# A change to a kernel

A Trainium2 kernel in raw Bass. Each change is traced through the code before it is run; then its result is given, and at the end why.

## The inputs

From the reference program:

~~~python
D_MODEL = 1024
BATCH = 1
SEQ = 512
DEPTH = 1
GRID_W = 64
HEAD_DIM = 64
A_HEADS = D_MODEL // (2 * HEAD_DIM)
A_KV_HEADS = A_HEADS // 4
A_WINDOW = 128
A_BLOCK = 128
B_HEADS = D_MODEL // (2 * HEAD_DIM)
B_KH_MAX = 8
B_KW = 16
D_FF = 4 * D_MODEL
EPS = 1e-6
A_WIDTH = A_HEADS * HEAD_DIM
A_KV_WIDTH = A_KV_HEADS * HEAD_DIM
B_WIDTH = B_HEADS * HEAD_DIM
IN_WIDTH = A_WIDTH + 2 * A_KV_WIDTH + 3 * B_WIDTH + 2 * D_MODEL
DEPTH_2 = 2
N_Q_HEADS = 8
N_KV_HEADS = 2
GQA_GROUP = N_Q_HEADS // N_KV_HEADS
ATTN_WIDTH = N_Q_HEADS * HEAD_DIM
KV_WIDTH = N_KV_HEADS * HEAD_DIM
N_CONV_GROUPS = 8
CONV_WIDTH = N_CONV_GROUPS * HEAD_DIM
MIX_WIDTH = ATTN_WIDTH + CONV_WIDTH
CONV_K = 3
WINDOW = 128
BLOCK = 128
D_FF_2 = 2816
NORM_EPS = 1e-6
Q_END = ATTN_WIDTH
K_END = Q_END + KV_WIDTH
V_END = K_END + KV_WIDTH
CB_END = V_END + CONV_WIDTH
CC_END = CB_END + CONV_WIDTH
CH_END = CC_END + CONV_WIDTH
IN_WIDTH_2 = CH_END
_drawn_inputs = setup_inputs
def setup_inputs(seed=0):
    out = dict(first_inputs(seed))
    for name, value in second_inputs(seed + 1).items():
        if name != "x":
            out[name + "_2"] = value
    return out
def setup_inputs(seed=0):
    import zlib
    import numpy as np
    out = dict(_drawn_inputs(seed))
    spreads = {}
    factors = {'norm_mix': 5.75,
     'b_gate': 21.407,
     'sink': 8.0,
     'rpb': 4.143,
     'attn_sink_2': 3.43,
     'norm_mlp': 6.297}
    for name, (base, spread) in spreads.items():
        noise = np.random.default_rng([zlib.crc32(name.encode()), seed]).standard_normal(out[name].shape)
        drawn = base * np.exp(spread * noise) if base else spread * noise
        out[name] = __import__('jax').numpy.asarray(drawn.astype(out[name].dtype))
    for name, factor in factors.items():
        out[name] = (out[name] * factor).astype(out[name].dtype)
    return out
~~~

## The kernel

This version passes the check below. Parts that the changes do not touch are left out, as marked.

~~~python
from contextlib import ExitStack
from dataclasses import dataclass
import numpy as np
from concourse import mybir
F32 = mybir.dt.float32
F32R = mybir.dt.float32r
ALU = mybir.AluOpType
ACT = mybir.ActivationFunctionType
AX_X = mybir.AxisListType.X
P = 128
TOKENS = 512
D_MODEL = 1024
HEAD = 64
HEADS = 8
KV_HEADS = 2
GROUP = HEADS // KV_HEADS
BLOCK = 128
BLOCKS = TOKENS // BLOCK
KT = D_MODEL // P
FF_RING = 8
FF1_TILES = 4096 // P
FF2_TILES = 2816 // P
LAYERS_2 = 2
EPS = 1e-6
SCALE = HEAD ** -0.5
MASKED = 1e30
UNIT = KT * P
UNITS_HELD = 3
Z_RING = 5
WARMING = 11
GRID_W = 64
GRID_R = TOKENS // GRID_W
WIN_W = 16
BLOCK_C = BLOCK // GRID_R
SPAN_C = 2 * BLOCK_C
REL_C = 31
REL_PAD = (BLOCK_C - 1 + SPAN_C) * GRID_R
REL_ROWS = GRID_R * HEADS
FINAL = 8
TURNS = KT * BLOCKS
SPLIT_SUMS = (1, 3, 4, 5, 6, 7)
HALF = TOKENS // 2
HALF_K = KT // 2
SLOT = HALF_K * P
CHUNKS_FF = {FF1_TILES: (4,) * 8, FF2_TILES: (2, 4, 4, 4, 4, 4)}
MLP_STAGES = (1, 2, 4, 5, 7)
SPLIT_AFTER = 7
B11, T1, T2, T4, B22, T3, B21 = range(7)
B12 = T2
PARTS = {"first": (B11, 2), "last": (B22, 2), "mixed": (T2, 2), "b21": (B21, 1)}
PLAIN_PARTS = {"plain_a": (B11, 2), "plain_b": (B22, 2)}
PARTS.update(PLAIN_PARTS)
PLAIN_SLOT = ((B11, B21), (B12, B22))
PART_OF = {B11: "first", T1: "first", B22: "last", T3: "last", T2: "mixed", T4: "mixed", B21: "b21"}
PRODUCTS = {"P1": (B11, "a11", "x"), "P2": (B21, "a12", "y"), "P3": (B22, "s4", "x"), "P4": (T4, "a22", "z"),
            "P5": (T1, "s1", "x"), "P6": (T2, "s2", "x"), "P7": (T3, "s3", "z")}
STEADY = ("P1", "P7", "P6", "P4", "P5", "P2", "P3")
LEAD = 2
COPY_AFTER = {"P1": "p1", "P6": "u1", "P5": "u3"}
COPY_BEFORE = {"P6": "p1", "P5": "u1", "P3": "u3"}
HALF_BLOCK = BLOCK // 2
WINDOW_1 = [(max(0, i - 1) * BLOCK, (min(BLOCKS, i + 2) - max(0, i - 1)) * BLOCK) for i in range(BLOCKS)]
WINDOW_2 = [(max(0, i - 1) * BLOCK, (i + 1 - max(0, i - 1)) * BLOCK) for i in range(BLOCKS)]
WINDOW_B = [(0, BLOCK + HALF_BLOCK)] + [(i * BLOCK - HALF_BLOCK, 2 * BLOCK) for i in (1, 2)] + \
           [((BLOCKS - 1) * BLOCK - HALF_BLOCK, BLOCK + HALF_BLOCK)]
CHUNKS_VB = [(0, HALF_BLOCK)] + [(j * BLOCK - HALF_BLOCK, BLOCK) for j in range(1, BLOCKS)] + \
            [(TOKENS - HALF_BLOCK, HALF_BLOCK)]
def whole_chunks(windows):
    return [[(s // BLOCK + c, c * BLOCK, slice(0, BLOCK)) for c in range(n // BLOCK)] for s, n in windows]
def shifted_chunks():
    def rows(c):
        return slice(0, HALF_BLOCK) if c == 0 else slice(HALF_BLOCK, BLOCK) if c == BLOCKS else slice(0, BLOCK)
    return [[(i, 0, rows(i)), ((i + 1) % BLOCKS, CHUNKS_VB[i][1] - rows(i + 1).start, rows(i + 1))] for i in range(BLOCKS)]
KEYS = {"a": WINDOW_1, "b": WINDOW_B, "c0": WINDOW_2, "c1": WINDOW_2}
CHUNKS = {"a": whole_chunks(WINDOW_1), "c0": whole_chunks(WINDOW_2), "c1": whole_chunks(WINDOW_2),
          "b": shifted_chunks()}
SINK = {"a": 0, "b": None, "c0": 1, "c1": 2}
GROUPED = ("a", "c0", "c1")
PACE = {"a": (2, 4, 6), "c0": (2, 4, 6), "c1": (2, 4, 6)}
BUFFERS = {"a": 1, "b": 1, "c0": 2, "c1": 2}
MIX_NORM = {"a": 0, "c0": 3, "c1": 6}
GAIN = {0: 0, 1: 1, 3: 4, 4: 5, 5: 6, 6: 7, 7: 8}
class Signal:
    def __init__(self, handle, step=1):
        self.s, self.step, self.value, self.at = handle, step, 0, {}
    def will(self, key):
        assert key not in self.at, key
        self.value += self.step
        self.at[key] = self.value
    def __getitem__(self, key):
        return self.at[key]
class Once:
    def __init__(self, engine):
        self.e, self.had = engine, {}
    def wait_ge(self, semaphore, value):
        if value > self.had.get(semaphore.name, 0):
            self.had[semaphore.name] = value
            self.e.wait_ge(semaphore, value)
# ... lines 99 to 108 left out
class Group:
    stage: int
    kind: str
    pair: int
    order: tuple
    plain: bool
class Plan:
    SIGNALS = {
        "fetch": (), "split_first": ("first_hi", "first_lo"), "split_v": ("w_hi", "w_lo_v"), "split_hi": ("w_hi",), "split_rest": ("w_lo_v",), "split_g": ("w_hi", "w_minus"), "k_step": (), "k_last": (),
        "h_tile": ("h_hi", "h_lo"), "gain_product": ("gain_product",),
        "square_first": ("squared",), "square_zero": ("squared", "square_sum"), "square": ("squared", "square_sum"), "square_last": ("squared",),
        "scaled_first": ("scaled_squared",), "scaled": ("scaled_squared", "scaled_sum"),
        "norm": ("norm_summed", "rooted", "rms_inv"),
        "sum_split": ("sum_hi", "sum_lo"), "norm_sum": ("norm_summed",), "norm_root": ("rooted",), "norm_inv": ("rms_inv",),
        "norm_twice": ("norm_summed", "scaled_summed", "mean_part", "mean_mixed", "rooted", "rms_inv"),
        "norm_first": ("first_rooted", "rms_first"), "rescale": ("rescaled",),
        "stack": ("stacked_hi",), "stack_lo": ("stacked_lo",), "v_evac": (), "v_turn": ("turned", "v_copied"),
        "project": ("project_hi",), "project_lo": ("project_lo",),
        "gate": ("gated",), "merge_a": (), "merge_b": ("merged", "mg_hi", "mg_lo"), "residual": (),
        "p_step": (), "p_last": ("p_mm",), "s_step": (), "s_last": ("s_mm",), "s_copy": ("s_copied",), "s_c22": ("s_c22",), "s_sum": ("s_summed",),
# ... lines 129 to 144 left out
    OF_SINKS = ("sink_shift", "row_total")
    def __init__(self, signals, units):
        self.sig, self.units, self.jobs = signals, units, []
# ... lines 148 to 153 left out
        self.turns, self.values, self.scores, self.groups, self.chunks = [], [], [], {}, {}
        self.slot, self.beside = 0, []
        self.current, self.ready_results, self.pending_norm = 0, [], None
        self.filling, self.waiting, self.quota, self.quota_over, self.filled = [], [], 0, 1, None
        self.h_last, self.x_result, self.phase_result = {}, {}, {}
    def add(self, job, key=(), r=None, z=None):
        self.jobs.append((job, key, r, z))
        for name in self.SIGNALS[job]:
            if name not in self.OF_SINKS or SINK[key[0]] is not None:
                self.sig[name].will(key)
        if r is not None and job not in ("k_step", "k_last"):
            self.sig["evacuated"].will(r)
    def value(self, name, key):
        return self.sig[name].s, self.sig[name].at[key]
    def later(self, slots, job, *key):
        self.beside.append((self.slot + slots, job, key))
        self.beside.sort(key=lambda step: step[0])
    def next_slot(self):
        while self.beside and self.beside[0][0] <= self.slot:
            self.run(*self.beside.pop(0)[1:])
        self.slot += 1
    def finish_beside(self):
        while self.beside:
            self.run(*self.beside.pop(0)[1:])
    def run(self, job, key):
        if job == "split":
            self.split(*key)
            return
        if job == "norm_first":
            self.add(job, (), None, self.z("rms_first", ()))
            return
        if job in ("sum_split", "split_rest") or job.startswith("s_") and len(key) == 1:
            key = key[0]
        if job == "norm_root":
            self.add(job, key[0], None, self.z("rms_inv", key[0]))
            return
        if job == "norm_inv":
            self.add(job, key[0])
            self.add("neg_rms", key[0])
            return
        if job == "norm_sum":
            self.values.append(("rooted", *key))
            key = key[0]
        if job in ("turn", "turn_out", "v_turn", "turn_totals"):
# ... lines 198 to 234 left out
    def z(self, name, key):
        self.z_uses.append((name, key))
        return len(self.z_uses) - 1
    def z_free(self, j):
        name, key = self.z_uses[j - Z_RING]
        return self.value(name, key)
# ... lines 241 to 255 left out
    def next_unit(self, r, slots=1):
        u = self.current
        self.unit_result[u] = r
        self.current += 1
        if u + UNITS_HELD < len(self.units):
            self.add("fetch", u + UNITS_HELD)
            self.later(slots, "split", u + UNITS_HELD)
    def result(self, unit, k_tiles, columns, source, bank=None):
        r = len(self.results)
        if bank is None:
            bank = (r if r < UNITS_HELD else r - 1) % 3
        self.results.append(Result(unit, k_tiles, columns, source, bank, self.banks.get(bank)))
        self.banks[bank] = r
        return r
    def steps(self, r, ks, slots=True):
        for k in ks:
            last = k == self.results[r].k_tiles - 1
            self.add("k_last" if last else "k_step", k, r)
            if last:
                self.sig["mm_done"].will(r)
            elif slots:
                self.next_slot()
    def dense(self, k_tiles, columns, source, closes_unit=True, bank=None, slots=1):
        r = self.result(self.current, k_tiles, columns, source, bank)
        self.steps(r, range(k_tiles))
        if closes_unit:
            self.next_unit(r, slots)
        self.next_slot()
        return r
    def dense_pair(self, k_tiles, source):
        pair = [self.result(self.current + n, k_tiles, 0, source) for n in range(2)]
        for r in pair:
            self.steps(r, range(k_tiles - 2))
        for r in pair:
            self.steps(r, [k_tiles - 2, k_tiles - 1])
            self.next_unit(r, 0)
            self.next_slot()
        return pair
    def dense_h(self, s):
        if self.ready_results:
            return self.ready_results.pop(0)
        r = self.dense(KT, 0, ("h", s), slots=0 if self.pending_norm is not None else 4 if s in MIX_NORM.values() else 1)
        self.h_last[s] = ("mm_done", r)
        if self.pending_norm is not None:
            self.norm(self.pending_norm)
            self.pending_norm = None
        return r
    def dense_first(self):
        results = [self.result(u, KT, 0, ("h", 0)) for u in range(UNITS_HELD)]
        for k in range(KT):
            self.add("h_tile", (0, k))
            self.add("split_first", k)
        for k in range(KT):
            self.square(0, k)
        for k in range(KT // 2):
            for r in results:
                self.steps(r, [k], slots=False)
        for r in results:
            self.steps(r, range(KT // 2, KT), slots=False)
            if r == results[-1]:
                self.norm(0)
# ... lines 317 to 334 left out
            self.add("norm", s, None, self.z("rms_inv", s))
            return
        self.values.append(("first_rooted", ()))
        self.add("norm_twice", s, None, (self.z("rooted", s), self.z("rms_inv", s)))
        self.add("neg_rms", s)
        self.later(12, "norm_first")
        for m in range(KT):
            self.later(16 + 4 * m, "rescale", m)
    def square(self, s, m):
        if m == 0:
            self.add("square_first", (s, m))
        else:
            self.add("square" if s > 0 else "square_zero", (s, m), None, self.z("square_sum", (s, m)))
    def norm_tile(self, s, m):
        self.add("h_tile", (s, m))
        self.square(s, m)
        if s in MLP_STAGES and m == 1:
            self.mix(s, 0, 4)
        if m == KT - 1 and s in SPLIT_SUMS:
            self.later(4, "sum_split", s)
        if s == 2:
            if m == 0:
                self.add("scaled_first", (s, m))
            else:
                self.add("scaled", (s, m), None, self.z("scaled_sum", (s, m)))
    def mix(self, s, j, slots):
        self.later(slots, "mix_full", s, j)
        self.later(slots + 2, "mix", s, j)
        self.later(slots + 5, "mix_hi", s, j)
        self.later(slots + 7, "mix_lo", s, j)
    def output_norm_tile(self, m):
        if m < KT - 1:
            self.square(FINAL, m)
            self.add("output_gain", (FINAL, m))
        else:
            self.add("square_last", (FINAL, m), None, self.z("norm_summed", FINAL))
            self.add("output_gain_last", (FINAL, m))
        if m == KT - 2:
            self.add("warm_root")
    def stack(self, s, what):
        r = self.dense_h(s)
        self.add("stack", (s, what), r, self.z("stacked_lo", (s, what)))
        self.later(2, "stack_lo", s, what)
    def project_v(self, s, t, first):
        r = self.dense_h(s)
        self.add("v_evac", (s, t), r, self.z("turned", (s, t)))
        self.later(first, "v_turn", s, t)
    def project(self, s, what, t):
        r = self.dense_h(s)
        self.add("project", (what, t), r, self.z("project_lo", (what, t)))
        self.later(4 if what == "kb" else 2, "project_lo", what, t)
    def qkv_gqa(self, s, after_v):
        self.stack(s, "k")
        self.project_v(s, None, after_v)
        for t in range(4):
            self.stack(s, t)
            if s == 0 and t == 1:
                self.add("split_rest", 2 * UNITS_HELD - 1)
# ... lines 393 to 405 left out
    def out_projection(self, source, s):
        self.block_first[s] = len(self.results)
        self.split_job = "split_late"
        n = self.begin_block(s)
        for m in range(KT):
            self.residual(m, self.dense(KT, 0, source, slots=6))
            if m < 2:
                self.load("a", n + m)
                self.load("b", n + m)
            elif m == 2:
                self.prepare_ahead(0)
            self.norm_tile(s, m)
    def residual(self, m, r):
        self.add("residual", m, r)
        self.results[r].x_before = self.x_result.get(m)
        self.x_result[m] = r
# ... lines 422 to 470 left out
    def load(self, part, n):
        if n < self.block_end:
            self.add(f"s_load_{part}", n)
    def prepare(self, n, slots=8):
        assert n == self.prepared
        self.prepared += 1
        if self.sg[n].plain:
            steps = ((0, "s_hi", (n, "plain_a")), (2, "s_hi", (n, "plain_b")), (2, "s_lo", (n, "plain_a")), (4, "s_lo", (n, "plain_b")))
        else:
            steps = ((0, "s_t13", (n,)), (1, "s_t2", (n,)), (1, "s_hi", (n, "first")), (2, "s_t4", (n,)),
                     (2, "s_hi", (n, "last")), (3, "s_lo", (n, "first")), (4, "s_hi", (n, "mixed")), (5, "s_lo", (n, "last")),
                     (6, "s_hi", (n, "b21")), (7, "s_lo", (n, "mixed")), (9, "s_lo", (n, "b21")))
        for after, job, key in steps:
            self.later(slots + after, job, *key)
# ... lines 485 to 556 left out
    def grouped(self):
        if self.waiting:
            self.filling += self.waiting
            self.waiting = []
            self.quota = -(-len(self.filling) // self.quota_over)
# ... lines 562 to 624 left out
    def prepare_ahead(self, slots):
        while self.prepared <= self.groups_done + 1 and self.prepared < self.block_end:
            self.prepare(self.prepared, slots)
            slots += 14
    def hidden_free(self, s, t):
        return self.phase_result[s] if t < FF_RING else self.chunk_last[s, t - FF_RING]
# ... lines 631 to 643 left out
def half(n):
    return slice(HEAD * n, HEAD * n + HEAD)
def block(i):
    return slice(i * BLOCK, (i + 1) * BLOCK)
def by_column(ap):
    return ap.rearrange("p (r c) -> p c r", r=GRID_R)
def column_major(ap):
    return ap.rearrange("p (c r) -> p c r", r=GRID_R)
def place(name, h):
    return h if name == "b" else 2 * (h % GROUP) + h // GROUP
def value_head(name, h):
    return h if name == "b" else h // GROUP
def two_blocks(nc, dram, out):
    stack = ExitStack()
    with stack:
        def sbuf(name, shape, dt=F32, on=stack):
            return on.enter_context(nc.sbuf_tensor(name, shape, dt))
        def signal(name, step=1):
            return Signal(stack.enter_context(nc.semaphore(name)), step)
# ... lines 663 to 669 left out
        gain_product = sbuf("gain_product", [P, KT])
# ... lines 671 to 681 left out
        h_hi = sbuf("h_hi", [P, KT, TOKENS], F32R)
        h_lo = sbuf("h_lo", [P, KT, TOKENS], F32R)
# ... lines 684 to 688 left out
        square_sum = sbuf("square_sum", [P, TOKENS])
# ... lines 690 to 706 left out
            part_b = sbuf("part_b", [P, TOKENS], F32, on)
            scaled_sum = sbuf("scaled_sum", [P, TOKENS], F32, on)
            h_mixed = sbuf("h_mixed", [P, 4, HALF], F32, on)
            with ExitStack() as raw_part:
                slot_raw = sbuf("slot_raw", [P, 2, 7, SLOT], F32, raw_part)
            slot_lo = sbuf("slot_lo", [P, 2, 7, SLOT], F32R, on)
        sbuf("under_w_lo", [P, UNITS_HELD * UNIT * 4], mybir.dt.uint8)
        with ExitStack() as on:
            sbuf("to_sum_lo", [P, 24 * TOKENS * 4], mybir.dt.uint8, on)
            sum_lo = sbuf("sum_lo", [P, TOKENS], F32R, on)
            sbuf("to_sum_hi", [P, 18 * TOKENS * 4], mybir.dt.uint8, on)
            sum_hi = sbuf("sum_hi", [P, TOKENS], F32R, on)
        with ExitStack() as on:
            x_gained = sbuf("x_gained", [P, KT, TOKENS], F32, on)
            sbuf("to_output", [P, 36 * TOKENS * 4], mybir.dt.uint8, on)
            output = sbuf("output", [P, KT, TOKENS], F32, on)
        with ExitStack() as on:
            qa = sbuf("qa", [P, HEADS, TOKENS], F32R, on)
            qb = sbuf("qb", [P, HEADS, TOKENS], F32R, on)
# ... lines 726 to 766 left out
        bank = [stack.enter_context(nc.psum_tensor(f"bank{i}", [P, TOKENS], F32)) for i in range(8)]
        dense_bank, score_bank, turn_bank, value_bank = bank[0:4], bank[3:5], bank[5:7], bank[7]
        names = dict.fromkeys(name for of in Plan.SIGNALS.values() for name in of)
        signals = {name: signal(name) for name in [*names, "mm_done", "evacuated", "ones_set", "ones_r_set", "eps_set", "rel_cleared", "piece_turned", "output_by_dve", "output_by_act"]}
        landed = [signal(f"w_landed{i}", 16) for i in range(UNITS_HELD)]
        first_landed = [signal(f"first_landed{q}", 16) for q in range(KT)]
        x_landed = [signal(f"x_landed{m}", 16) for m in range(KT)]
        x_back = [signal(f"x_back{m}", 16) for m in range(KT)]
        in_landed = {name: signal(f"{name}_landed", 16) for name in
                     ("gains", "identity", "far_1", "sinks", "gate_bias", "conv_w", "far_2", "rel", "bias")}
        signals["rel_kept"] = signal("rel_kept", 16)
        for i in range(UNITS_HELD):
            signals[f"w_added{i}"] = signal(f"w_added{i}", 16)
        out_stored = signal("out_stored", 16)
        a_landed, b_landed = ([signal(f"s_{name}_landed{n}", 16) for n in range(2)] for name in ("a", "b"))
        kb_twice = signal("kb_twice", 16)
        units = plan_units(dram)
        plan = Plan(signals, units)
        jobs = plan.all()
        done = plan.value
        signals["rel_kept"].will(())
        queries = {"a": qa, "c0": q2, "c1": q2}
        keys_hi = {"a": ka_hi, "c0": k2_hi, "c1": k2_hi}
# ... lines 790 to 796 left out
        def unit_lo(u):
            return raw_lo[u % UNITS_HELD] if u in plan.lo_in_place else w_lo[u % UNITS_HELD]
        def span_of(t, n, name):
            first, count = PARTS[name]
            if name in PLAIN_PARTS:
                return t[:, n % 2, first:first + 2 * count - 1:2, :]
            return t[:, n % 2, first:first + count, :].rearrange("p a n -> p (a n)")
        def group_source(n):
            group = plan.sg[n]
            if group.kind == "relu":
                return dram["w_up"][group.pair]
            ffn = "ffn1" if group.stage in (2, 5) else "ffn2"
            return dram[f"{ffn}_{'wg' if group.kind == 'gate' else 'wu'}"][0 if group.stage < 5 else 1, group.pair]
        def strassen_before(g):
            return max((n for n in range(g) if not plan.sg[n].plain), default=None)
        def zs_of(g):
            return z[plan.sz1[g] % Z_RING], z[plan.sz2[g] % Z_RING]
        def mixed_operand(s, what, k):
            if what == "a11":
                return h_hi[:, 2 * k, first_half], h_lo[:, 2 * k, first_half], ("h_lo", (s, 2 * k))
            if what == "a12":
                return h_hi[:, 2 * k + 1, first_half], h_lo[:, 2 * k + 1, first_half], ("h_lo", (s, 2 * k + 1))
            if what == "a22":
                return h_hi[:, 2 * k + 1, second_half], h_lo[:, 2 * k + 1, second_half], ("h_lo", (s, 2 * k + 1))
            i = ("s3", "s1", "s2", "s4").index(what)
            return hs_hi[:, i, k, :], hs_lo[:, i, k, :], ("mix_lo", (s, k))
# ... lines 823 to 846 left out
        def product_pairs(name, h):
            if name == "b":
                return [(qb[:, h, :], kb_hi[:, h, :]), (qb[:, h, :], kb_lo[:, h, :])]
            kv = h // GROUP
            return [(queries[name][:, h, :], keys_hi[name][:, kv, :]), (queries[name][:, h, :], keys_lo[name][:, kv, :])]
        def scores_need(name, h):
            return ("project_lo", ("qb", h // 2)) if name == "b" else ("stacked_lo", (MIX_NORM[name], h % GROUP))
        def values_need(name):
            return ("v_copied", (0, 3)) if name == "b" else ("v_lo", (MIX_NORM[name], None))
# ... lines 856 to 862 left out
        def turn_freed(n):
            job, key = plan.turns[n]
            if job == "turn":
                return done("turn_lo" if key[0] in GROUPED else "turn_copied", key)
            if job == "v_turn":
                return done("v_lo" if key[1] is None else "v_copied", key)
            return done("normalised" if job == "turn_totals" else "y_lo", key)
        def score_free(n):
            if n < 2:
                return done("evacuated", UNITS_HELD)
            return done("biased", plan.scores[n - 2])
        def stats(t, i, g):
            return t[:, i % 2, 4 * g:4 * g + 4]
        def by_place(t, name, i, g):
            first, step = place(name, 4 * g), place(name, 4 * g + 1) - place(name, 4 * g)
            return t[:, i % 2, first:first + 3 * step + 1:step]
        def x_is(s, m):
            if s == 0:
                return x_landed[m].s, 16
            return done("evacuated", x_of[s, m])
        x_of = {}
        for job, key, r, _ in jobs:
            if job == "residual":
                x_of["now", key] = r
            elif job in ("h_tile", "square", "square_first", "square_last", "output_gain", "output_gain_last") and key[0] > 0:
                x_of[key] = x_of["now", key[1]]
        def stack_copies(s, what):
            name = name_of[s]
            q, k_hi, k_lo = queries[name], keys_hi[name], keys_lo[name]
            if what == "k":
                return ([(kv, k_hi[half(to), kv, :]) for kv in range(KV_HEADS) for to in range(2)],
                        [(kv, k_hi[half(kv), kv, :], k_lo[half(to), kv, :]) for kv in range(KV_HEADS) for to in range(2)])
            tile = [q[:, what, :], q[:, GROUP + what, :]]
            return ([(n, tile[n][half(n), :]) for n in range(2)],
                    [(n, tile[n][half(n), :], tile[n][half(1 - n), :]) for n in range(2)])
        def project_copies(key):
            what, t = key
            if what == "qb":
                return ([(n, qb[half(n), 2 * t + n, :]) for n in range(2)],
                        [(n, qb[half(n), 2 * t + n, :], qb[half(1 - n), 2 * t + n, :]) for n in range(2)])
            return ([(n, kb_hi[half(n), 2 * t + n, :]) for n in range(2)],
                    [(n, kb_hi[half(n), 2 * t + n, :], kb_lo[half(n), 2 * t + n, :]) for n in range(2)])
        def first_part(q):
            return slice(P * q, P * q + P)
        def gate_buffer(n):
            if n < KT:
                return (square_sum, gates_a)[n % 2][:, :]
            return gates_b[:, n % 2, :]
        def h_gain(s, m):
            return gain_product[:, m:m + 1] if s == 2 else gains[:, GAIN[s], m:m + 1]
        piece_bank = [*bank[3:7], *(bank[q] for q in range(3) if q != plan.results[-1].bank), bank[plan.results[-1].bank], value_bank]
        def turn_output(engine, n):
            piece, at = divmod(n, BLOCKS)
            turn = engine.transpose(piece_bank[piece][:, block(at)], x_gained[:, KT // 2 * (piece // BLOCKS) + at, block(piece % BLOCKS)], identity[:, :])
            if at == BLOCKS - 1:
                turn.then_inc(signals["piece_turned"].s, 1)
# ... lines 919 to 1109 left out
        for job, key, r, zs in jobs:
            if job == "v_evac":
                v_result[key], v_buffer[key] = r, zs
        def scalar_program(engine):
# ... lines 1114 to 1116 left out
            def buffer(j):
                if j >= Z_RING:
                    act.wait_ge(*plan.z_free(j))
                return z[j % Z_RING][:, :]
            def square(key, to, m, event, scale=1.0):
                act.wait_ge(*x_is(*key))
                engine.activation(to, x[:, m, :], ACT.Square, scale=scale).then_inc(event.s, 1)
            for job, key, r, zs in jobs:
# ... lines 1125 to 1136 left out
                elif job == "h_tile":
# ... lines 1138 to 1207 left out
                        act.wait_ge(*done("mm_done", plan.hidden_free(s, 2 * pair + n)))
                        hi = engine.activation(act_hi[(2 * pair + n) % FF_RING][:, :], value[:, :], ACT.Copy)
                    hi.then_inc(signals["act_hi"].s, 1)
                elif job == "square_first":
                    s, m = key
                    if s > 0:
                        act.wait_ge(*done("sum_lo" if s - 1 in SPLIT_SUMS else "norm_summed", s - 1))
                    if s - 1 in MLP_STAGES:
                        act.wait_ge(*done("s_out", h_until[s][1][0]))
                    square(key, square_sum[:, :], m, signals["squared"])
                elif job in ("square", "square_zero", "square_last"):
                    square(key, buffer(zs), key[1], signals["squared"])
                elif job == "scaled_first":
                    square(key, scaled_sum[:, :], key[1], signals["scaled_squared"], gains[:, 2, key[1]:key[1] + 1])
                elif job == "scaled":
                    square(key, buffer(zs), key[1], signals["scaled_squared"], gains[:, 2, key[1]:key[1] + 1])
                elif job == "sum_split":
                    act.wait_ge(*done("square_sum", (key, KT - 1)))
                    if key > SPLIT_SUMS[0]:
                        act.wait_ge(*done("norm_summed", SPLIT_SUMS[SPLIT_SUMS.index(key) - 1]))
                    engine.activation(sum_hi[:, :], square_sum[:, :], ACT.Copy).then_inc(signals["sum_hi"].s, 1)
                elif job in ("norm", "norm_root"):
                    act.wait_ge(*done("norm_summed", key))
                    act.wait_ge(signals["eps_set"].s, 1)
                    engine.activation(buffer(zs), value_bank[:, :], ACT.Sqrt, bias=eps_col[:, :], scale=1 / D_MODEL).then_inc(signals["rooted"].s, 1)
                elif job == "norm_twice":
                    act.wait_ge(*done("mean_mixed", key))
                    engine.activation(buffer(zs[1]), z[zs[0] % Z_RING][:, :], ACT.Sqrt, bias=0.0, scale=1.0).then_inc(signals["rooted"].s, 1)
                elif job == "norm_first":
                    engine.activation(buffer(zs), value_bank[:, :], ACT.Sqrt, bias=eps_col[:, :], scale=1 / D_MODEL).then_inc(signals["first_rooted"].s, 1)
# ... lines 1238 to 1255 left out
                elif job == "conv_hi":
                    act.wait_ge(*done("conv_out", key))
                    engine.activation(cv_hi[:, key[1], :], z[conv_buffer[key] % Z_RING][:, :], ACT.Copy).then_inc(signals["project_hi"].s, 1)
                elif job == "conv_own":
                    layer, f = key
# ... lines 1261 to 1265 left out
                elif job == "gate":
# ... lines 1267 to 1274 left out
                    else:
                        act.wait_ge(*done("evacuated", merge_result[n - 2]))
                    engine.activation(gate_buffer(n), z[zs % Z_RING][:, :], ACT.Sigmoid, bias=gate_bias[:, n:n + 1]).then_inc(signals["gated"].s, 1)
                elif job == "merge_b":
                    act.wait_ge(*done("merged", key))
                    engine.activation(mg_hi[:, key, :], z[zs % Z_RING][:, :], ACT.Copy).then_inc(signals["mg_hi"].s, 1)
                elif job == "exps":
                    name, i, g = key
# ... lines 1283 to 1331 left out
                elif job == "output":
                    act.wait_ge(*done("norm_summed", FINAL))
                    engine.activation(token_root[:, :], value_bank[:, 0:BLOCKS], ACT.Sqrt, bias=eps_col[:, :], scale=1 / D_MODEL).then_inc(signals["rooted"].s, 1)
                    act.wait_ge(*done("inverted", FINAL))
                    for piece in range(1, KT, 2):
                        act.wait_ge(signals["piece_turned"].s, piece + 1)
# ... lines 1338 to 1343 left out
        for job, key, r, zs in jobs:
# ... lines 1345 to 1350 left out
        def block_before(name, i):
            if i > 0:
                return name, i - 1
            return ("c0", BLOCKS - 1) if name == "c1" else None
        def stats_before(name, i):
            if i >= 2:
                return name, i - 2
            return {"a": None, "b": ("a", i + 2), "c0": ("b", i + 2), "c1": ("c0", i + 2)}[name]
        def vector_program(engine):
# ... lines 1360 to 1364 left out
            def scale_out(r, to, s, view=None):
                src, scale = dense_bank[plan.results[r].bank][:, :], rms_inv[:, :]
                if view is not None:
                    src, scale, to = view(src), view(scale), column_major(to)
                v.wait_ge(*done("rms_inv", s))
                v.wait_ge(*done("mm_done", r))
                engine.tensor_tensor(to, src, scale, ALU.mult).then_inc(signals["evacuated"].s, 1)
            def buffer(j):
                if j >= Z_RING:
                    v.wait_ge(*plan.z_free(j))
                return z[j % Z_RING][:, :]
            def rest(lo, value, hi, event):
                engine.tensor_tensor(lo, value, hi.bitcast(F32), ALU.subtract).then_inc(signals[event].s, 1)
            for job, key, r, zs in jobs:
                if job == "split_first":
                    v.wait_ge(*done("first_hi", key))
                    rest(all_lo[:, :, first_part(key)], all_raw[:, :, first_part(key)], all_hi[:, :, first_part(key)], "first_lo")
                elif job in ("split_v", "split_rest"):
                    s, width = key % UNITS_HELD, units[key][1]
                    v.wait_ge(*done("w_hi", key))
                    rest(unit_lo(key)[:, 0:width], w_raw[s][:, 0:width], w_hi[s][:, 0:width], "w_lo_v")
                elif job == "h_tile":
                    s, m = key
                    v.wait_ge(*done("h_hi", key))
                    if s == 2:
                        v.wait_ge(*done("gain_product", ()))
                    engine.scalar_tensor_tensor(h_lo[:, m, :], x[:, m, :], h_gain(s, m), h_hi[:, m, :].bitcast(F32),
                                                ALU.mult, ALU.subtract).then_inc(signals["h_lo"].s, 1)
                elif job == "mix":
                    s, j = key
                    v.wait_ge(*done("mix_full", key))
# ... lines 1396 to 1501 left out
                    last.then_inc(signals["act_lo"].s, 1)
                elif job == "neg_rms":
                    v.wait_ge(*done("rms_inv", key))
                    engine.tensor_scalar(neg_rms[:, :], rms_inv[:, :], -1.0, None, ALU.mult).then_inc(signals["neg_rms"].s, 1)
                elif job == "square_zero":
                    v.wait_ge(*done("squared", key))
                    if key[1] > 1:
                        v.wait_ge(*done("square_sum", (0, key[1] - 1)))
                    engine.tensor_tensor(square_sum[:, :], square_sum[:, :], z[zs % Z_RING][:, :], ALU.add).then_inc(signals["square_sum"].s, 1)
                elif job == "sum_split":
                    v.wait_ge(*done("sum_hi", key))
                    rest(sum_lo[:, :], square_sum[:, :], sum_hi[:, :], "sum_lo")
                elif job == "norm_inv":
                    v.wait_ge(*done("rooted", key))
                    engine.reciprocal(rms_inv[:, :], z[root_buffer[key] % Z_RING][:, :]).then_inc(signals["rms_inv"].s, 1)
                elif job == "norm":
                    v.wait_ge(*done("rooted", key))
                    engine.reciprocal(rms_inv[:, :], z[zs % Z_RING][:, :]).then_inc(signals["rms_inv"].s, 1)
                elif job == "norm_twice":
                    mean, scaled_bank = buffer(zs[0]), mixing_bank
# ... lines 1522 to 1526 left out
                    v.wait_ge(*done("rooted", key))
                    engine.reciprocal(rms_inv[:, :], z[zs[1] % Z_RING][:, :]).then_inc(signals["rms_inv"].s, 1)
                elif job == "norm_first":
                    v.wait_ge(*done("first_rooted", ()))
                    engine.reciprocal(rms_first[:, :], z[zs % Z_RING][:, :]).then_inc(signals["rms_first"].s, 1)
                elif job == "rescale":
                    (m,) = key
# ... lines 1534 to 1536 left out
                elif job == "gain_product":
                    v.wait_ge(in_landed["gains"].s, 16)
                    engine.tensor_tensor(gain_product[:, :], gains[:, 2, :], gains[:, 3, :], ALU.mult).then_inc(signals["gain_product"].s, 1)
                elif job == "neg_sinks":
                    v.wait_ge(in_landed["sinks"].s, 16)
# ... lines 1542 to 1700 left out
                elif job == "output":
                    v.wait_ge(*done("rooted", FINAL))
                    engine.reciprocal(token_inv[:, :], token_root[:, :]).then_inc(signals["inverted"].s, 1)
                    v.wait_ge(*done("inverted", FINAL))
                    for piece in range(0, KT, 2):
                        v.wait_ge(signals["piece_turned"].s, piece + 1)
# ... lines 1707 to 1713 left out
        for job, key, r, zs in jobs:
# ... lines 1715 to 1722 left out
        def factor(r):
            return 0.5 if plan.results[r].source[0] == "act" and plan.results[r].source[1] > 1 else 1.0
        def gpsimd_program(engine):
            pool = Once(engine)
            for job, key, r, zs in jobs:
                if job == "split_g":
                    s, width = key % UNITS_HELD, units[key][1]
                    pool.wait_ge(*done("w_minus", key))
                    engine.dma_start(w_lo[s][:, 0:width].bitcast(F32), w_raw[s][:, 0:width], accum_op=ALU.add).then_inc(signals[f"w_added{s}"].s, 16)
                elif job in ("square", "scaled"):
                    scaled = job == "scaled"
                    to = (scaled_sum if scaled else square_sum)[:, :]
                    name = "scaled_squared" if scaled else "squared"
                    pool.wait_ge(*done(name, key))
                    if key[1] > 1:
                        pool.wait_ge(*done("scaled_sum" if scaled else "square_sum", (key[0], key[1] - 1)))
                    engine.tensor_tensor(to, to, z[zs % Z_RING][:, :], ALU.add).then_inc(signals["scaled_sum" if scaled else "square_sum"].s, 1)
                elif job == "rel_bias":
                    rel_in, rel_out = (z[j % Z_RING] for j in zs)
                    for j in zs:
                        pool.wait_ge(*plan.z_free(j))
                    for i in range(GRID_R):
                        engine.dma_start(rel_in[i * HEADS:(i + 1) * HEADS, 0:GRID_R * REL_C].rearrange("h (a b) -> h a b", a=GRID_R),
                                         dram["rpb"][:, GRID_R - 1 - i:2 * GRID_R - 1 - i, :]).then_inc(in_landed["rel"].s, 16)
                    engine.memset(rel_out[0:REL_ROWS, 0:REL_PAD], 0.0).then_inc(signals["rel_cleared"].s, 1)
                    pad = GRID_R * GRID_R
                    pool.wait_ge(in_landed["rel"].s, 16 * GRID_R)
                    pool.wait_ge(signals["rel_cleared"].s, 1)
                    engine.tensor_scalar(rel_out[0:REL_ROWS, pad:pad + REL_C * GRID_R].rearrange("p (d r) -> p d r", r=GRID_R),
                                         rel_in[0:REL_ROWS, 0:GRID_R * REL_C].rearrange("p (r d) -> p d r", r=GRID_R),
                                         1 / SCALE, 0.0, ALU.mult, ALU.add).then_inc(signals["rel_spread"].s, 1)
                    pool.wait_ge(*done("rel_kept", ()))
                    for c in range(BLOCK_C):
                        off = (BLOCK_C - 1 - c) * GRID_R
                        engine.dma_start(rel_bias[c * GRID_R:(c + 1) * GRID_R, :, :],
                                         dram["rel_scratch"].rearrange("(r h) x -> r h x", h=HEADS)[:, :, off:off + 2 * BLOCK]).then_inc(in_landed["bias"].s, 16)
                elif job in ("project", "project_lo") and key[0] == "kb":
                    event, tile = ("project_hi", kb_hi) if job == "project" else ("project_lo", kb_lo)
                    pool.wait_ge(*done(event, key))
                    for n in range(2):
                        h = 2 * key[1] + n
                        engine.dma_start(tile[half(1 - n), h, :].bitcast(F32), tile[half(n), h, :].bitcast(F32)).then_inc(kb_twice.s, 16)
                elif job == "mask_bias":
# ... lines 1766 to 1768 left out
                    heads = lambda t, a, b: t[:, 4 * g:4 * g + 4, :].rearrange("p h (j r) -> p h j r", r=GRID_R)[:, :, a:b, :]
                    pool.wait_ge(in_landed["bias"].s, 16 * BLOCK_C)
                    if i == 0:
                        pool.wait_ge(*done("multiplied", ("a", BLOCKS - 1, 1, len(CHUNKS["a"][BLOCKS - 1]) - 1)))
                    else:
                        pool.wait_ge(*done("biased", ("b", i - 1, g, GROUP - 1)))
                    for (a, b), sign, base, event in ((lower, 1, GRID_R - 1, "bias_half"), (upper, -1, (WIN_W - 1) * GRID_R, "bias_masked")):
                        in_place = i == 1 and sign < 0
                        if sign < 0:
                            pool.wait_ge(*done("bias_half", key))
                        engine.affine_select(out=heads(masked_bias, a - first, b - first),
                                             in_=heads(masked_bias, a, b) if in_place else heads(rel_bias, a, b),
                                             compare_op=ALU.is_ge, fill=-MASKED, base=base + sign * GRID_R * a,
                                             pattern=[[0, 4], [sign * GRID_R, b - a], [0, GRID_R]], channel_multiplier=-sign).then_inc(signals[event].s, 1)
                elif job == "merge_b":
                    m = key
                    pool.wait_ge(*done("merged", m))
                    engine.dma_start(x[:, m, :], dram["x"][m * P:(m + 1) * P, :]).then_inc(x_back[m].s, 16)
                elif job == "invert":
                    name, i = key
                    pool.wait_ge(*done("row_inv", key))
                    if block_before(name, i):
                        pool.wait_ge(*done("turned", block_before(name, i)))
                    engine.tensor_copy(wide[name].rearrange("p (h d) -> p h d", d=HEAD),
                                       row_inv[:, i % 2, :].unsqueeze(2).broadcast_to([P, HEADS, HEAD])).then_inc(signals["widened"].s, 1)
                elif job == "conv_h":
                    layer, f = key
                    pool.wait_ge(*done("evacuated", r))
                    if f > 0:
                        pool.wait_ge(*done("conv_back_2", (layer, f - 1)))
                    engine.tensor_tensor(conv_u[:, 2:TOKENS + 2], z[zs % Z_RING][:, :], conv_c[:, :], ALU.mult).then_inc(signals["conv_u"].s, 1)
                elif job == "conv_b":
                    pool.wait_ge(*done("evacuated", r))
# ... lines 1802 to 1805 left out
            def fetch(u):
                s, (src, width) = u % UNITS_HELD, units[u]
                if u < 2 * UNITS_HELD:
                    sp.wait_ge(*done("first_lo", KT - 1))
                elif u - UNITS_HELD in plan.lo_in_place:
                    sp.wait_ge(*done("mm_done", plan.unit_result[u - UNITS_HELD]))
                else:
                    sp.wait_ge(*done(plan.lo_by[u - UNITS_HELD], u - UNITS_HELD))
                engine.dma_start(w_raw[s][:, 0:width], src).then_inc(landed[s].s, 16)
# ... lines 1815 to 1859 left out
def chunk_units(n_tiles):
    chunks, start = [], 0
    for size in CHUNKS_FF[n_tiles]:
        together = KT // size
        chunks.append((start, size, [range(m, m + together) for m in range(0, KT, together)]))
        start += size
    return chunks
def plan_units(dram):
    units = []
    def column_tiles(w, tiles):
        units.extend((w[t].rearrange("p k n -> p (k n)"), w.shape[2] * w.shape[3]) for t in tiles)
    def mlp(w_down, n_tiles):
        at = 0
        for _, _, chunk in chunk_units(n_tiles):
            for _ in chunk:
                units.append((w_down[at], UNIT))
                at += 1
# ... lines 1877 to 1891 left out
def tiled(w, width=P, columns=None, rows=None):
    if rows is not None:
        w = w[rows]
    if columns is not None:
        w = w[:, columns]
    k, n = w.shape
    return np.ascontiguousarray(w.reshape(k // P, P, n // width, width).transpose(2, 1, 0, 3))
def down_units(w):
    w = w.reshape(-1, P, KT, P)
    return np.stack([w[start:start + size, :, ms.start:ms.stop, :].transpose(1, 0, 2, 3).reshape(P, UNIT)
                     for start, size, units in chunk_units(w.shape[0]) for ms in units])
def paired(w):
    k, n = w.shape
    blocks = w.reshape(HALF_K, 2, P, n // (2 * P), 2, P).transpose(3, 2, 1, 4, 0, 5).reshape(n // (2 * P), P, 4, SLOT)
    return np.ascontiguousarray(blocks[:, :, [0, 1, 3, 2], :])
def head_order():
    return np.concatenate([np.arange(HEAD) + HEAD * h for m in range(GROUP) for h in (m, m + GROUP)])
def distances():
    query = np.arange(BLOCK)[:, None]
    both = np.abs(query + BLOCK - np.arange(3 * BLOCK)[None, :])
    past = query + BLOCK - np.arange(2 * BLOCK)[None, :]
    slopes = 2.0 ** -(np.arange(HEADS) + 1.0)[None, :, None] / SCALE
    return ((-slopes * np.where(both <= BLOCK, both, MASKED)[:, None, :]).astype(np.float32),
            (-slopes * np.where((past >= 0) & (past < BLOCK), past, MASKED)[:, None, :]).astype(np.float32))
def kernel(**inputs):
# ... lines 1917 to 1963 left out
    dram = {name: nc.dram_tensor(f"{name}_dram", v.shape, mybir.dt.from_np(v.dtype), kind="ExternalInput").ap()
            for name, v in arrays.items()}
    dram["rel_scratch"] = nc.dram_tensor("rel_scratch_dram", (GRID_R * HEADS, REL_PAD), F32, kind="Internal").ap()
    out = nc.dram_tensor("out_dram", (TOKENS, D_MODEL), F32, kind="ExternalOutput").ap()
# ... lines 1968 to 1971 left out
~~~

## The check

Each version is built for the chip and then run in the instruction-level simulator with its race detector on. The run must end, and the outputs must be finite and agree with the reference within bounds. A version can fail by a data race, a semaphore race, a deadlock, NaN or inf, wrong values, a read of memory that it has not written, or a refusal by the build. The simulator fills memory that was never written with NaN and refuses most reads of bytes that still belong to an earlier tile.

## Change 1, to the kernel above

~~~diff
--- before.py
+++ after.py
@@ -115,8 +115,8 @@
 class Plan:
     SIGNALS = {
         "fetch": (), "split_first": ("first_hi", "first_lo"), "split_v": ("w_hi", "w_lo_v"), "split_hi": ("w_hi",), "split_rest": ("w_lo_v",), "split_g": ("w_hi", "w_minus"), "k_step": (), "k_last": (),
-        "h_tile": ("h_hi", "h_lo"), "gain_product": ("gain_product",),
-        "square_first": ("squared",), "square_zero": ("squared", "square_sum"), "square": ("squared", "square_sum"), "square_last": ("squared",),
+        "h_tile": ("h_hi",), "h_rest": ("h_lo",), "gain_product": ("gain_product",),
+        "square_first": ("squared",), "square_zero": ("squared", "square_sum"), "square": ("squared", "square_sum"), "square_add": ("squared", "square_added"), "square_fold": ("square_sum",), "square_last": ("squared",),
         "scaled_first": ("scaled_squared",), "scaled": ("scaled_squared", "scaled_sum"),
         "norm": ("norm_summed", "rooted", "rms_inv"),
         "sum_split": ("sum_hi", "sum_lo"), "norm_sum": ("norm_summed",), "norm_root": ("rooted",), "norm_inv": ("rms_inv",),
@@ -160,7 +160,7 @@
         self.jobs.append((job, key, r, z))
         for name in self.SIGNALS[job]:
             if name not in self.OF_SINKS or SINK[key[0]] is not None:
-                self.sig[name].will(key)
+                self.sig[name].will((key, KT - 1) if job == "square_fold" else key)
         if r is not None and job not in ("k_step", "k_last"):
             self.sig["evacuated"].will(r)
     def value(self, name, key):
@@ -182,7 +182,7 @@
         if job == "norm_first":
             self.add(job, (), None, self.z("rms_first", ()))
             return
-        if job in ("sum_split", "split_rest") or job.startswith("s_") and len(key) == 1:
+        if job in ("sum_split", "split_rest", "square_fold") or job.startswith("s_") and len(key) == 1:
             key = key[0]
         if job == "norm_root":
             self.add(job, key[0], None, self.z("rms_inv", key[0]))
@@ -304,6 +304,7 @@
         results = [self.result(u, KT, 0, ("h", 0)) for u in range(UNITS_HELD)]
         for k in range(KT):
             self.add("h_tile", (0, k))
+            self.add("h_rest", (0, k))
             self.add("split_first", k)
         for k in range(KT):
             self.square(0, k)
@@ -341,17 +342,22 @@
         for m in range(KT):
             self.later(16 + 4 * m, "rescale", m)
     def square(self, s, m):
-        if m == 0:
+        if m == 0 or m == 1 and 0 < s < FINAL:
             self.add("square_first", (s, m))
+        elif 0 < s < FINAL:
+            self.add("square_add", (s, m), None, self.z("square_added", (s, m)))
+            if m == KT - 1:
+                self.later(5, "square_fold", s)
         else:
             self.add("square" if s > 0 else "square_zero", (s, m), None, self.z("square_sum", (s, m)))
     def norm_tile(self, s, m):
         self.add("h_tile", (s, m))
+        self.later(2, "h_rest", s, m)
         self.square(s, m)
         if s in MLP_STAGES and m == 1:
             self.mix(s, 0, 4)
         if m == KT - 1 and s in SPLIT_SUMS:
-            self.later(4, "sum_split", s)
+            self.later(7, "sum_split", s)
         if s == 2:
             if m == 0:
                 self.add("scaled_first", (s, m))
@@ -713,6 +719,8 @@
         sbuf("under_w_lo", [P, UNITS_HELD * UNIT * 4], mybir.dt.uint8)
         with ExitStack() as on:
             sbuf("to_sum_lo", [P, 24 * TOKENS * 4], mybir.dt.uint8, on)
+            with ExitStack() as sums:
+                square_odd = sbuf("square_odd", [P, TOKENS], F32, sums)
             sum_lo = sbuf("sum_lo", [P, TOKENS], F32R, on)
             sbuf("to_sum_hi", [P, 18 * TOKENS * 4], mybir.dt.uint8, on)
             sum_hi = sbuf("sum_hi", [P, TOKENS], F32R, on)
@@ -777,6 +785,7 @@
         signals["rel_kept"] = signal("rel_kept", 16)
         for i in range(UNITS_HELD):
             signals[f"w_added{i}"] = signal(f"w_added{i}", 16)
+        signals["square_added"] = signal("square_added_by_dma", 16)
         out_stored = signal("out_stored", 16)
         a_landed, b_landed = ([signal(f"s_{name}_landed{n}", 16) for n in range(2)] for name in ("a", "b"))
         kb_twice = signal("kb_twice", 16)
@@ -884,7 +893,7 @@
         for job, key, r, _ in jobs:
             if job == "residual":
                 x_of["now", key] = r
-            elif job in ("h_tile", "square", "square_first", "square_last", "output_gain", "output_gain_last") and key[0] > 0:
+            elif job in ("h_tile", "square", "square_add", "square_first", "square_last", "output_gain", "output_gain_last") and key[0] > 0:
                 x_of[key] = x_of["now", key[1]]
         def stack_copies(s, what):
             name = name_of[s]
@@ -1214,8 +1223,8 @@
                         act.wait_ge(*done("sum_lo" if s - 1 in SPLIT_SUMS else "norm_summed", s - 1))
                     if s - 1 in MLP_STAGES:
                         act.wait_ge(*done("s_out", h_until[s][1][0]))
-                    square(key, square_sum[:, :], m, signals["squared"])
-                elif job in ("square", "square_zero", "square_last"):
+                    square(key, (square_sum, square_odd)[m][:, :], m, signals["squared"])
+                elif job in ("square", "square_add", "square_zero", "square_last"):
                     square(key, buffer(zs), key[1], signals["squared"])
                 elif job == "scaled_first":
                     square(key, scaled_sum[:, :], key[1], signals["scaled_squared"], gains[:, 2, key[1]:key[1] + 1])
@@ -1383,7 +1392,7 @@
                     s, width = key % UNITS_HELD, units[key][1]
                     v.wait_ge(*done("w_hi", key))
                     rest(unit_lo(key)[:, 0:width], w_raw[s][:, 0:width], w_hi[s][:, 0:width], "w_lo_v")
-                elif job == "h_tile":
+                elif job == "h_rest":
                     s, m = key
                     v.wait_ge(*done("h_hi", key))
                     if s == 2:
@@ -1508,6 +1517,9 @@
                     if key[1] > 1:
                         v.wait_ge(*done("square_sum", (0, key[1] - 1)))
                     engine.tensor_tensor(square_sum[:, :], square_sum[:, :], z[zs % Z_RING][:, :], ALU.add).then_inc(signals["square_sum"].s, 1)
+                elif job == "square_fold":
+                    v.wait_ge(*done("square_added", (key, KT - 1)))
+                    engine.tensor_tensor(square_sum[:, :], square_sum[:, :], square_odd[:, :], ALU.add).then_inc(signals["square_sum"].s, 1)
                 elif job == "sum_split":
                     v.wait_ge(*done("sum_hi", key))
                     rest(sum_lo[:, :], square_sum[:, :], sum_hi[:, :], "sum_lo")
@@ -1729,6 +1741,12 @@
                     s, width = key % UNITS_HELD, units[key][1]
                     pool.wait_ge(*done("w_minus", key))
                     engine.dma_start(w_lo[s][:, 0:width].bitcast(F32), w_raw[s][:, 0:width], accum_op=ALU.add).then_inc(signals[f"w_added{s}"].s, 16)
+                elif job == "square_add":
+                    s, m = key
+                    pool.wait_ge(*done("squared", key))
+                    if m > 3:
+                        pool.wait_ge(*done("square_added", (s, m - 2)))
+                    engine.dma_start((square_sum, square_odd)[m % 2][:, :], z[zs % Z_RING][:, :], accum_op=ALU.add).then_inc(signals["square_added"].s, 16)
                 elif job in ("square", "scaled"):
                     scaled = job == "scaled"
                     to = (scaled_sum if scaled else square_sum)[:, :]
~~~

### Trace

1. Hunks in order.
- `SIGNALS`: `h_tile` keeps `h_hi`, and the new `h_rest` carries `h_lo`. New `square_add` carries `squared` and `square_added`; new `square_fold` carries `square_sum`.
- `add`: `square_fold` registers under `(key, KT - 1)`.
- `run`: `square_fold` unwraps its one-element key.
- `dense_first`: `h_rest` follows `h_tile`.
- `square`/`norm_tile`: for stages 1 to 7, m=0 and m=1 are `square_first`, m=2..7 are `square_add`, and a fold comes 5 slots later. `sum_split` moves from 4 to 7 slots; `h_rest` comes 2 slots later.
- SBUF: `square_odd`, 2048 bytes, is freed before `sum_lo` is placed, so both share an address.
- Semaphore: one `square_added`, step 16.
- `x_of`, scalar, vector and gpsimd programs: new branches for these jobs. The Pool adds become accumulating DMAs.

2. Keys. Does every waited key exist? For s=1, `square_added` gets (1,2)=16, (1,3)=32, (1,4)=48, (1,5)=64, (1,6)=80, (1,7)=96. The fold registers `square_sum` at (1,7), and `sum_split` asks for `("square_sum", (key, KT - 1))`, which is that key. Stage 0 still uses `square_zero` and FINAL still uses `square`, whose `key[1] > 1` waits name (8,1)..(8,5), all registered there. `square_first` with m=1 indexes `(square_sum, square_odd)[m]`, and stages 0 and 8 reach it with m=0 only. Keys agree.

3. Semaphore object. The dict comprehension first makes a step-1 `square_added`, then `signals["square_added"] = signal("square_added_by_dma", 16)` replaces it before `Plan(signals, units)`. The plan, waits and increments therefore share the second one. The 16 matches the Trainium skill's DMA increment rule.

4. Operand legality. The new DMA is fp32 SBUF to fp32 SBUF with `accum_op=ALU.add`, issued from gpsimd. The Trainium skill (DMA: Bandwidth & Descriptors) places accumulation on the GpSimd path, which is where it is. Source and destination are both [128, 512] without repeated elements. The vector fold has two fp32 [128, 512] inputs, both starting at partition 0. Legal.

5. Seeds. Does DMA m=2 find `square_sum` written? Scalar runs `square_first` 0, then 1, then `square_add` 2. Pool waits for `squared` at (s,2), a value counted after both earlier activations. DMA m=3 waits for (s,3), after `square_odd` was written at m=1. Both seeds are in place.

6. The middle trips on Pool for s=1, with no earlier stage in the count:
- m=2: wait `squared`(1,2); `if m > 3` is false; issue DMA A into `square_sum`, due to bring the semaphore to 16.
- m=3: wait `squared`(1,3); again no wait on `square_added`; issue DMA B into `square_odd`, also +16 on the same semaphore.
- m=4: wait `squared`(1,4), then `square_added` at (1,2), which is 16; issue DMA C into `square_sum`.
Is anything ordering A before B? `squared`(1,3) comes from scalar, whose `buffer(zs)` waits for the ring use five places back. A's own slot is one z use and B's is a later one. With Z_RING=5, that wait would name A only if B's use were exactly five after it, and even then it would itself be a wait on `square_added`. The printed stage 1 path takes one z use per tile in `square`, and `residual` takes none. So B can be issued with A still in flight.

7. What does the m=4 wait of 16 prove? Each DMA posts its 16 as separate +1 increments from 16 engines. With A and B both outstanding, 9 from A and 7 from B also make 16. The destinations differ, but the semaphore does not. The same skill page says that two DMAs in flight sharing one semaphore let a wait pass before the earlier one has landed, and that being on one queue is no substitute for waiting on the first DMA's semaphore. The wait at 16 can be met by either DMA's increments, and B is always issued before Pool reaches that wait. If it passes early, DMA C reads and rewrites `square_sum` bytes that A is still writing, which that page says loses an addition.

8. Last trips. m=5 waits for (1,3)=32 with C possibly in flight: A+B+C can mix. m=6 waits for 48 with the m=5 DMA out. m=7 waits for 64 with the m=6 DMA out. The pattern holds for every stage 1 to 7. The slot-return waits have the same flaw: `self.z("square_added", (s, m))` makes scalar wait for an intermediate multiple of 16 before overwriting a z buffer while a neighbouring DMA may be outstanding. The fold's wait is at the stage's last value, (1,7)=96, which needs all six DMAs complete, so that one is unambiguous. The next stage's first DMA follows squares of x values that depend on the normalisation of the previous stage, hence on its fold.

9. Does the surrounding code rely on this form? `landed`, `x_landed`, `a_landed`, `b_landed` and `w_added{i}` each keep a semaphore per slot or tile. `in_landed["rel"]` and `in_landed["bias"]` take many DMAs, but their printed waits are for the whole total (16 * GRID_R, 16 * BLOCK_C). The new count is waited for at intermediate values with more than one DMA in flight on it, which neither printed form shows.

10. Address sharing of `square_odd` and `sum_lo`. Within a stage, vector runs the fold (slot 5), then `sum_split` (slot 7), which also waits for `sum_hi`, which scalar sends after the fold's `square_sum`. So `sum_lo` is written after the last read of `square_odd`. Across stages, scalar's m=1 write follows `x_is(s, 1)`, a residual built on values scaled with `rms_inv` of stage s-1, which, where that stage is in `SPLIT_SUMS`, needs the matmul reading `sum_lo`; for s=3 the chain goes back to the `rms_inv` of stage 1. Closed by that chain. The bytes are now live from m=1 on instead of from after m=7; the tensors of the other stacks lying there are partly in left-out lines, so that overlap stays open.

11. `h_rest` delayed. Stage 0 issues it immediately. Later it comes two slots on, and vector still waits for `h_hi`. Printed `mixed_operand` names `("h_lo", ...)` as its need, so the late write is waited for there. The dense operand's waits are left out.

12. Fold delayed. For s=2 the norm is not split; could `norm_twice` precede the fold on vector? In the printed `dense_h`, a pending norm follows a full `dense`, which advances 8 slots, more than 5, but stage 2 is an MLP stage and its norm is issued from left-out lines, so this does not answer it. How `norm` schedules the sum for the split stages is left out, so a cycle is neither shown nor excluded there.

13. Weighing. The firm finding is in step 6: Pool's wait for 16 with two unordered DMAs, each contributing to one semaphore. It arises in the first normalised stage, on every schedule of issue, because Pool issues m=3 before it waits. The data overlap on `square_sum` is only its consequence, possible on some timings, and the aliasing of `square_odd` is open. The version is expected to be stopped at the `square_added` wait of m=4 in stage 1, as a wait that different increments can meet.

Verdict before the run: it fails with a semaphore race (chance of passing: 8 in 100).

### Result

The version failed with a semaphore race.

~~~text
SemaphoreRace: Pool (I-26518) waits for semaphore $235 square_added_by_dma >= 16, which can be met by Pool (I-26513) (incremented it to 16) and also by Pool (I-26515) (incremented it to 32): on hardware the wait may pass after either.
~~~

## Trying a fix

Steps 6 and 7 found it: for stage 1, I-26513 is the m=2 DMA (16), I-26515 the m=3 DMA (32), and I-26518 the m=4 DMA waiting for 16. Each parity needs its own semaphore, and the fold must then wait for m=6 and m=7.

~~~diff
--- before.py
+++ after.py
@@ -117,5 +117,5 @@
         "fetch": (), "split_first": ("first_hi", "first_lo"), "split_v": ("w_hi", "w_lo_v"), "split_hi": ("w_hi",), "split_rest": ("w_lo_v",), "split_g": ("w_hi", "w_minus"), "k_step": (), "k_last": (),
         "h_tile": ("h_hi",), "h_rest": ("h_lo",), "gain_product": ("gain_product",),
-        "square_first": ("squared",), "square_zero": ("squared", "square_sum"), "square": ("squared", "square_sum"), "square_add": ("squared", "square_added"), "square_fold": ("square_sum",), "square_last": ("squared",),
+        "square_first": ("squared",), "square_zero": ("squared", "square_sum"), "square": ("squared", "square_sum"), "square_add": ("squared",), "square_fold": ("square_sum",), "square_last": ("squared",),
         "scaled_first": ("scaled_squared",), "scaled": ("scaled_squared", "scaled_sum"),
         "norm": ("norm_summed", "rooted", "rms_inv"),
@@ -162,4 +162,6 @@
             if name not in self.OF_SINKS or SINK[key[0]] is not None:
                 self.sig[name].will((key, KT - 1) if job == "square_fold" else key)
+        if job == "square_add":
+            self.sig[f"square_added{key[1] % 2}"].will(key)
         if r is not None and job not in ("k_step", "k_last"):
             self.sig["evacuated"].will(r)
@@ -346,5 +348,5 @@
             self.add("square_first", (s, m))
         elif 0 < s < FINAL:
-            self.add("square_add", (s, m), None, self.z("square_added", (s, m)))
+            self.add("square_add", (s, m), None, self.z(f"square_added{m % 2}", (s, m)))
             if m == KT - 1:
                 self.later(5, "square_fold", s)
@@ -786,5 +788,6 @@
         for i in range(UNITS_HELD):
             signals[f"w_added{i}"] = signal(f"w_added{i}", 16)
-        signals["square_added"] = signal("square_added_by_dma", 16)
+        for n in range(2):
+            signals[f"square_added{n}"] = signal(f"square_added{n}", 16)
         out_stored = signal("out_stored", 16)
         a_landed, b_landed = ([signal(f"s_{name}_landed{n}", 16) for n in range(2)] for name in ("a", "b"))
@@ -1519,5 +1522,6 @@
                     engine.tensor_tensor(square_sum[:, :], square_sum[:, :], z[zs % Z_RING][:, :], ALU.add).then_inc(signals["square_sum"].s, 1)
                 elif job == "square_fold":
-                    v.wait_ge(*done("square_added", (key, KT - 1)))
+                    for m in (KT - 2, KT - 1):
+                        v.wait_ge(*done(f"square_added{m % 2}", (key, m)))
                     engine.tensor_tensor(square_sum[:, :], square_sum[:, :], square_odd[:, :], ALU.add).then_inc(signals["square_sum"].s, 1)
                 elif job == "sum_split":
@@ -1746,6 +1750,6 @@
                     pool.wait_ge(*done("squared", key))
                     if m > 3:
-                        pool.wait_ge(*done("square_added", (s, m - 2)))
-                    engine.dma_start((square_sum, square_odd)[m % 2][:, :], z[zs % Z_RING][:, :], accum_op=ALU.add).then_inc(signals["square_added"].s, 16)
+                        pool.wait_ge(*done(f"square_added{m % 2}", (s, m - 2)))
+                    engine.dma_start((square_sum, square_odd)[m % 2][:, :], z[zs % Z_RING][:, :], accum_op=ALU.add).then_inc(signals[f"square_added{m % 2}"].s, 16)
                 elif job in ("square", "scaled"):
                     scaled = job == "scaled"
~~~

Each semaphore now has one DMA in flight: Pool waits for m-2 before adding m, and the fold waits for both last additions before the next stage can start. Ring waits name the matching parity. The number of semaphores is unchanged. The main remaining risk is the address of square_odd, now live from m=1, against tensors in left-out lines; the later sum_split is a smaller one. Chance of passing: 66 in 100.

The patched version passed the check.

The run confirms that one semaphore per parity removes the race, with two accumulating DMAs still able to overlap; the patched version was not run on a chip. The patch cures the fault and gives up nothing: the fold already needed all six additions. That the next stage's first DMAs follow the fold rests partly on left-out lines. The forecast's doubts about `square_odd` and the later `sum_split` brought no failure. The printed code shows no further place to mend.

## Why change 1 failed

The Trainium skill (DMA: Bandwidth & Descriptors) gives the rule: engines finish independently and post +1 each, so with two DMAs in flight on one semaphore an intermediate count does not tell which has landed. Before the change, the Pool `tensor_tensor` used a step-1 completion count, and from m=2 on each add waited for the one before.

By the same page a chip could be harmed: m=4 could accumulate into `square_sum` while m=2 still does, losing an addition (not run).

The trace in hindsight. Steps 6 and 7 decided it, and their arithmetic holds. One wording in step 13 is false: stage 1 is not the first normalised stage, since `dense_first` calls `self.norm(0)`; it is the first stage that uses `square_add`. The finding does not rest on it. The slot-return flaw of step 8 is absent from the patched version, since `self.z` now names the parity semaphore and each value has one possible source. The patched version keeps the `square_odd` aliasing, the 7-slot `sum_split` and the delayed `h_rest`, so the doubts of steps 10, 11 and 12 raised no objection in the simulator; that settles nothing about a chip. Those three steps rested partly on left-out lines.

To carry over. When compute adds become DMAs that alternate between two buffers, list, for each wait on a completion count, the DMAs that may be issued before it passes. Check that each of them that increments the waited semaphore is either counted by the wait or issued only after the counted ones have completed.
